# A change to a kernel

A Trainium2 kernel in raw Bass. Each change is traced through the code before it is run; then its result is given, and at the end why.

## The reference

~~~python
import jax, jax.numpy as jnp
from jax import lax
import numpy as np
D_MODEL = 2048
BATCH = 1
SEQ = 512
DEPTH = 1
CHUNK = 64
HEAD_DIM = 64
EPS = 1e-5
A_Q_HEADS = 16
A_KV_HEADS = 4
A_GROUP = A_Q_HEADS // A_KV_HEADS
A_WINDOW = 128
A_PREV_CHUNKS = A_WINDOW // CHUNK - 1
A_WIDTH = A_Q_HEADS * HEAD_DIM
A_KV_WIDTH = A_KV_HEADS * HEAD_DIM
B_HEADS = 16
B_PREV_CHUNKS = 8
B_REL_CLIP = 256
B_WIDTH = B_HEADS * HEAD_DIM
IN_WIDTH = A_WIDTH + 2 * A_KV_WIDTH + 3 * B_WIDTH
D_FF = 4 * D_MODEL
NEG_INF = -1e30
kernel_name = "gated_chunk_hybrid_swa_relbias_encoder"
def rms_norm(x, g):
    xf = x.astype(jnp.float32)
    y = xf * lax.rsqrt(jnp.mean(xf * xf, axis=-1, keepdims=True) + EPS)
    return (y * g.astype(jnp.float32)).astype(x.dtype)
def gather_band(k, n_prev):
    b, s, h, d = k.shape
    nc = s // CHUNK
    kc = k.reshape(b, nc, CHUNK, h, d)
    kp = jnp.pad(kc, ((0, 0), (n_prev, 0), (0, 0), (0, 0), (0, 0)))
    band = jnp.stack([kp[:, j:j + nc] for j in range(n_prev + 1)], axis=2)
    return band.reshape(b, nc, (n_prev + 1) * CHUNK, h, d)
def band_valid(nc, n_prev):
    c = np.arange(nc)[:, None]
    j = np.arange((n_prev + 1) * CHUNK)[None, :]
    return jnp.asarray(c - n_prev + j // CHUNK >= 0)
def band_rel(n_prev):
    i = np.arange(CHUNK)[:, None]
    j = np.arange((n_prev + 1) * CHUNK)[None, :]
    return n_prev * CHUNK + i - j
def chunk_band_attention(q, k, v, n_prev, bias, sinks):
    b, s, hk, g, dh = q.shape
    nc = s // CHUNK
    kw = (n_prev + 1) * CHUNK
    qc = q.reshape(b, nc, CHUNK, hk, g, dh)
    kb = gather_band(k, n_prev)
    vb = gather_band(v, n_prev)
    sc = jnp.einsum('bnqhgd,bnkhd->bnhgqk', qc, kb).astype(jnp.float32) * (dh ** -0.5) + bias
    valid = band_valid(nc, n_prev)[None, :, None, None, None, :]
    sc = jnp.where(valid, sc, NEG_INF)
    if sinks is not None:
        sink = jnp.broadcast_to(sinks.astype(jnp.float32)[None, None, :, :, None, None],
                                sc.shape[:-1] + (1,))
        p = jax.nn.softmax(jnp.concatenate([sc, sink], axis=-1), axis=-1)[..., :kw]
    else:
        p = jax.nn.softmax(sc, axis=-1)
    o = jnp.einsum('bnhgqk,bnkhd->bnqhgd', p.astype(v.dtype), vb)
    return o.reshape(b, s, hk * g * dh)
def alibi_bias():
    slopes = (2.0 ** (-8.0 * np.arange(1, A_Q_HEADS + 1) / A_Q_HEADS)).astype(np.float32)
    dist = np.abs(band_rel(A_PREV_CHUNKS)).astype(np.float32)
    bias = -slopes.reshape(A_KV_HEADS, A_GROUP)[:, :, None, None] * dist[None, None]
    return jnp.asarray(bias)
def rel_pos_bias(table):
    idx = np.clip(band_rel(B_PREV_CHUNKS), -B_REL_CLIP, B_REL_CLIP) + B_REL_CLIP
    return table.astype(jnp.float32)[:, idx][:, None]
def setup_inputs(seed: int = 0) -> dict:
    key = jax.random.key(seed)
    ks = jax.random.split(key, 16)
    f32 = jnp.float32
    def w(k, shape, fan_in):
        return jax.random.normal(k, shape, f32) * (fan_in ** -0.5)
    return {
        "x": jax.random.normal(ks[0], (BATCH, SEQ, D_MODEL), f32),
        "norm_mix_g": 1.0 + 0.05 * jax.random.normal(ks[1], (DEPTH, D_MODEL), f32),
        "w_in": w(ks[2], (DEPTH, D_MODEL, IN_WIDTH), D_MODEL),
        "a_sinks": 0.5 * jax.random.normal(ks[3], (DEPTH, A_KV_HEADS, A_GROUP), f32),
        "b_rel_bias": 0.1 * jax.random.normal(ks[4], (DEPTH, B_HEADS, 2 * B_REL_CLIP + 1), f32),
        "w_branch_a": w(ks[5], (DEPTH, A_WIDTH, D_MODEL), A_WIDTH),
        "w_branch_b": w(ks[6], (DEPTH, B_WIDTH, D_MODEL), B_WIDTH),
        "w_gate": w(ks[7], (DEPTH, D_MODEL, 2 * D_MODEL), D_MODEL),
        "w_out": w(ks[8], (DEPTH, D_MODEL, D_MODEL), D_MODEL),
        "norm_mlp_g": 1.0 + 0.05 * jax.random.normal(ks[9], (DEPTH, D_MODEL), f32),
        "w_mlp_in": w(ks[10], (DEPTH, D_MODEL, D_FF), D_MODEL),
        "w_mlp_out": w(ks[11], (DEPTH, D_FF, D_MODEL), D_FF),
        "norm_final_g": 1.0 + 0.05 * jax.random.normal(ks[12], (D_MODEL,), f32),
    }
def reference(x, norm_mix_g, w_in, a_sinks, b_rel_bias, w_branch_a, w_branch_b, w_gate,
              w_out, norm_mlp_g, w_mlp_in, w_mlp_out, norm_final_g):
    b, s, _ = x.shape
    bias_a = alibi_bias()
    h = x
    for l in range(DEPTH):
        xn = rms_norm(h, norm_mix_g[l])
        proj = xn @ w_in[l]
        o1 = A_WIDTH
        o2 = o1 + A_KV_WIDTH
        o3 = o2 + A_KV_WIDTH
        o4 = o3 + B_WIDTH
        o5 = o4 + B_WIDTH
        q_a = proj[..., :o1].reshape(b, s, A_KV_HEADS, A_GROUP, HEAD_DIM)
        k_a = proj[..., o1:o2].reshape(b, s, A_KV_HEADS, HEAD_DIM)
        v_a = proj[..., o2:o3].reshape(b, s, A_KV_HEADS, HEAD_DIM)
        q_b = proj[..., o3:o4].reshape(b, s, B_HEADS, 1, HEAD_DIM)
        k_b = proj[..., o4:o5].reshape(b, s, B_HEADS, HEAD_DIM)
        v_b = proj[..., o5:].reshape(b, s, B_HEADS, HEAD_DIM)
        att_a = chunk_band_attention(q_a, k_a, v_a, A_PREV_CHUNKS, bias_a, a_sinks[l])
        att_b = chunk_band_attention(q_b, k_b, v_b, B_PREV_CHUNKS,
                                     rel_pos_bias(b_rel_bias[l]), None)
        y_a = att_a @ w_branch_a[l]
        y_b = att_b @ w_branch_b[l]
        gates = jax.nn.sigmoid(xn @ w_gate[l])
        merged = gates[..., :D_MODEL] * y_a + gates[..., D_MODEL:] * y_b
        h = h + merged @ w_out[l]
        hn = rms_norm(h, norm_mlp_g[l])
        u = jnp.square(jax.nn.relu(hn @ w_mlp_in[l]))
        h = h + u @ w_mlp_out[l]
    return rms_norm(h, norm_final_g)
_drawn_inputs = setup_inputs
def setup_inputs(seed=0):
    import zlib
    import numpy as np
    out = dict(_drawn_inputs(seed))
    spreads = {}
    factors = {'norm_mix_g': 4.055, 'a_sinks': 52.776, 'b_rel_bias': 8.0, 'norm_mlp_g': 2.921}
    for name, (base, spread) in spreads.items():
        noise = np.random.default_rng([zlib.crc32(name.encode()), seed]).standard_normal(out[name].shape)
        drawn = base * np.exp(spread * noise) if base else spread * noise
        out[name] = __import__('jax').numpy.asarray(drawn.astype(out[name].dtype))
    for name, factor in factors.items():
        out[name] = (out[name] * factor).astype(out[name].dtype)
    return out
~~~

## The kernel

This version passes the check below. Parts that the changes do not touch are left out, as marked.

~~~python
from contextlib import ExitStack
import numpy as np
import concourse.bass as bass
from concourse import mybir
F32 = mybir.dt.float32
F32R = mybir.dt.float32r
ALU = mybir.AluOpType
ACT = mybir.ActivationFunctionType
AX = mybir.AxisListType
P = 128
D = 2048
SEQ = 512
CHUNK = 64
DH = 64
A_HEADS, A_KV, B_HEADS = 16, 4, 16
HEADS = A_HEADS + B_HEADS
A_WIDTH, A_KVW, B_WIDTH = A_HEADS * DH, A_KV * DH, B_HEADS * DH
REL = 256
D_FF = 4 * D
# ... lines 20 to 22 left out
KB = D // P
TT = SEQ // P
CB = 256
KU = 4
QC = 512
LAND, SPLIT = 4, 2
FC = D_FF // D
# ... lines 30 to 36 stand in the diff
COL0 = {("q", "a"): 0, ("k", "a"): A_WIDTH, ("v", "a"): A_WIDTH + A_KVW,
        ("q", "b"): A_WIDTH + 2 * A_KVW, ("k", "b"): A_WIDTH + 2 * A_KVW + B_WIDTH,
        ("v", "b"): A_WIDTH + 2 * A_KVW + 2 * B_WIDTH}
UNITS1 = KU * len(BLOCKS)
# ... lines 41 to 50 left out
def head_tiles(h):
    out, at = [], 0
    for t in range(TT):
        first = max(0, t - 1) if h < A_HEADS else 0
        n = (t - first + 1) * P
        if h < A_HEADS:
            bank, col = ((4, 0), (4, P), (5, 0), (5, 2 * P))[t]
        else:
            bank, col = ((4, 0), (4, P), (5, 0), (6, 0))[t]
# ... lines 60 to 63 left out
    tiles = head_tiles(h)
    return max(i for i in range(TT) if tiles[i][2] == tiles[t][2]) + 1
PV_BANK = 7
PROBS = sum(n for _, n, _, _, _ in head_tiles(HEADS - 1))
def build(nc, x, norm_mix_g, w_in, a_sinks, b_rel_bias, w_branch_a, w_branch_b, w_gate, w_out,
# ... lines 69 to 71 left out
    out_tiles = out[0].rearrange("(t p) d -> p t d", p=P)
# ... lines 73 to 75 left out
    wout, wup, wdown = rows(w_out), rows(w_mlp_in), rows(w_mlp_out)
    with ExitStack() as ctx:
        def sb(name, shape, dt=F32, into=ctx):
            return into.enter_context(nc.sbuf_tensor(name, shape, dt))
        def sem(name):
            return ctx.enter_context(nc.semaphore(name))
        bank = ctx.enter_context(nc.psum_tensor("bank", [P, 8, 512], F32))
# ... lines 83 to 86 left out
        xn_hi = sb("xn_hi", [P, KB, SEQ], F32R)
        xn_lo = sb("xn_lo", [P, KB, SEQ], F32R)
        side = sb("side", [P, 4096])
# ... lines 90 to 92 left out
        stat = sb("stat", [P, 6, TT])
# ... lines 94 to 110 left out
        at_hi = sb("at_hi", [P, KB, SEQ], F32R)
        at_lo = sb("at_lo", [P, KB, SEQ], F32R)
        gain_row = sb("gain_row", [P, D])
        x_tok = stream[:].rearrange("p (t d) -> p t d", t=TT)
# ... lines 115 to 117 left out
        h_norm = side[:].rearrange("p (s d) -> p s d", s=2)
        first_gain = side[:, 0:D]
# ... lines 120 to 134 left out
        var_ready = sem("var_ready")
        root_ready = sem("root_ready")
        rms_ready = sem("rms_ready")
        normed = sem("normed")
        turned = sem("turned")
        turned_hi = sem("turned_hi")
        turned_lo = sem("turned_lo")
# ... lines 142 to 144 left out
        unit_used = sem("unit_used")
# ... lines 146 to 170 left out
        gain2_landed = sem("gain2_landed")
        gain3_landed = sem("gain3_landed")
        tile_done = sem("tile_done")
        tile_added = sem("tile_added")
# ... lines 175 to 178 left out
        final_ready = sem("final_ready")
        stored = sem("stored")
        B2 = UNITS1 // 4
# ... lines 182 to 190 stand in the diff
        @block.sync
        def _(sp):
            def load(b, u, src, width):
                s = u % LAND
                if not (isinstance(b, int) and b == 0):
                    sp.wait_ge(unit_lo, 4 * b + (u - LAND + 1))
                dst = landing[:, s, :].rearrange("p (k n) -> p k n", n=width)
                sp.dma_start(dst, src).then_inc(unit_landed[s], 16)
# ... lines 199 to 201 left out
            def strip(h):
                if h >= 2:
                    sp.wait_ge(biased, TT * (h - 1))
                if h < A_HEADS:
                    sp.dma_start(strips[:, h % 2, 0:2 * P], alibi_in[h]).then_inc(strip_landed[h % 2], 16)
                else:
                    if h == A_HEADS:
                        sp.wait_ge(rel_stored, 16)
                    row = bass.AP(rel_rows.tensor, (h - A_HEADS) * REL_ROW, [[1, P], [1, STRIP]])
                    sp.dma_start(strips[:, h % 2, :], row).then_inc(strip_landed[h % 2], 16)
            for t in range(TT):
                sp.dma_start(x_tok[:, t, :], x_tiles[:, t, :]).then_inc(x_landed[t], 16)
                if t == 0:
                    sp.dma_start(first_gain, norm_mix_g[0:1, :].partition_broadcast(P)).then_inc(gain1_landed, 16)
            n = 0
            for c, (kind, mixer, i) in enumerate(BLOCKS):
# ... lines 218 to 221 left out
                for u in range(KU):
                    load(c, u, w[:, KU * u:KU * (u + 1), col:col + CB], CB)
                    if c == 0 and u == 0:
                        sp.wait_ge(rel_extended, 1)
                        sp.dma_start(rel_rows, rel_table).then_inc(rel_stored, 16)
# ... lines 227 to 236 left out
            with sp.Fori(0, LOOP2) as i:
                for j in range(2):
                    b = i * PER2 + (B2 + 3 * j)
                    load_branches(b, i * 2 + j)
                    load_block(b + 1, wga, i * (2 * CB) + (2 + j) * CB)
# ... lines 242 to 250 stand in the diff
                                sp.wait_ge(merged, NBR)
                            else:
                                sp.wait_ge(tile_added, TT * (r - 1))
                            sp.dma_start(x_again[:, r % 2], x_tiles[:, :, r * QC:(r + 1) * QC])\
                                .then_inc(x2_landed[r % 2], 16)
                    if q == 0 and u == 6:
                        sp.dma_start(gain_row[:], norm_mlp_g[0:1, :].partition_broadcast(P))\
                            .then_inc(gain2_landed, 16)
# ... lines 259 to 261 left out
            def load_down(b, k):
                for q in range(4):
                    for u in range(8):
# ... lines 265 to 281 stand in the diff
                s = u % SPLIT
                act.wait_ge(unit_landed[u % LAND], 16 * b + 16)
# ... lines 284 to 295 stand in the diff
                pair = bank[:, 2 * (c % 2):2 * (c % 2) + 2, :]
                if kind == "g":
# ... lines 298 to 302 left out
                if kind == "q":
# ... lines 304 to 306 left out
                    if mixer == "a":
                        r = (i % 2) * DH
                        for hh in range(4):
                            src = bank[(hh % 2) * DH:(hh % 2 + 1) * DH, 2 * (c % 2) + hh // 2, :]
                            ins = nc.scalar.activation(q_hi[r:r + DH, hh, :], src, ACT.Copy, scale=DH ** -0.5)
                    else:
                        ins = nc.scalar.activation(q_hi[:, 2 * (i % 2):2 * (i % 2) + 2, :], pair, ACT.Copy,
                                                   scale=DH ** -0.5)
                elif kind == "k":
                    if mixer == "b" and i:
                        act.wait_ge(scores_done, A_HEADS + 4 * (i - 1))
                    ins = nc.scalar.activation(k_hi[:, slot_of(mixer, i)], pair, ACT.Copy)
# ... lines 319 to 360 left out
            def root(t):
                act.wait_ge(var_ready, t + 1)
                nc.scalar.activation(stat[:, 2, t:t + 1], stat[:, 1, t:t + 1], ACT.Sqrt).then_inc(root_ready, 1)
# ... lines 364 to 374 stand in the diff
            split(B2, 0)
            stage(UNITS1 - 2)
# ... lines 377 to 388 left out
            def gates(b, u, s, m, nb):
                act.wait_ge(unit_used, 4 * b + (u + 1))
# ... lines 391 to 421 left out
            merged_part(2)
            for u in range(4):
# ... lines 424 to 430 stand in the diff
                    split(b + u // 4, u % 4)
                    if u == 1 and extra is not None:
                        extra()
                    if u == 2 and prev is not None:
# ... lines 435 to 452 stand in the diff
                                     ACT.Relu).then_inc(relu_done, 1)
                act.wait_ge(sq_done, count + 1)
                nc.scalar.activation(xn_hi[:, 2 * j:2 * j + 2, :].rearrange("p b n -> p (b n)"), relu_sq, ACT.Copy)\
                    .then_inc(hidden_hi, 1)
            def up(b, count, started):
                for j in range(CB_CHUNK):
                    for u in range(4):
                        if j or u > 1 or not started:
                            split(b + j, u)
                        if u == 1 and j:
                            hidden(b + j - 1, j - 1, count + (j - 1))
            def down(b, count):
                for q in range(4):
                    for u in range(8):
                        split(b + 2 * q + u // 4, u % 4)
                        if q == 0 and u == 1:
                            hidden(b - 1, CB_CHUNK - 1, count + (CB_CHUNK - 1))
            up(B4, 0, True)
            with act.Fori(0, FC - 1) as f:
                down(f * 16 + (B4 + 8), f * CB_CHUNK)
# ... lines 473 to 492 stand in the diff
            def step(ins):
                steps[0] += 1
                ins.then_inc(stat_step, 1)
                dve.wait_ge(stat_step, steps[0])
            def split(b, u):
                s = u % SPLIT
                dve.wait_ge(unit_hi, 4 * b + (u + 1))
                nc.vector.tensor_tensor(w_lo[:, s, :], landing[:, u % LAND, :], w_hi[:, s, :].bitcast(F32),
                                        ALU.subtract).then_inc(unit_lo, 1)
            def inverse_rms(t0, t1, quarters, squares_count, roots_count):
                dve.wait_ge(squared, squares_count)
                if quarters > 1:
                    step(nc.vector.tensor_reduce(stat[:, 0, t0:t1], squares[:, t0:t1, 0:quarters], AX.X, ALU.add))
                    total = stat[:, 0, t0:t1]
                else:
                    total = squares[:, t0:t1, 0:1].rearrange("p t o -> p (t o)")
                v, root, r, a, c = (stat[:, k, t0:t1] for k in (1, 2, 3, 4, 5))
                nc.vector.tensor_scalar(v, total, 1.0 / D, EPS, ALU.mult, ALU.add).then_inc(var_ready, 1)
                dve.wait_ge(root_ready, roots_count)
                step(nc.vector.reciprocal(r, root))
                step(nc.vector.tensor_tensor(a, r, r, ALU.mult))
                step(nc.vector.tensor_tensor(c, a, v, ALU.mult))
# ... lines 515 to 527 stand in the diff
                    return
                dve.wait_ge(proj_hi, ready_count(c))
                pair = bank[:, 2 * (c % 2):2 * (c % 2) + 2, :]
                if kind == "q":
                    if mixer == "a":
                        r = (i % 2) * DH
                        for hh in range(4):
                            src = bank[(hh % 2) * DH:(hh % 2 + 1) * DH, 2 * (c % 2) + hh // 2, :]
                            ins = nc.vector.scalar_tensor_tensor(
                                out=q_lo[r:r + DH, hh, :], in0=src, scalar=DH ** -0.5,
                                in1=q_hi[r:r + DH, hh, :].bitcast(F32), op0=ALU.mult, op1=ALU.subtract)
                    else:
                        s = slice(2 * (i % 2), 2 * (i % 2) + 2)
                        ins = nc.vector.scalar_tensor_tensor(
# ... lines 542 to 551 left out
                ins.then_inc(proj_ready, 1)
            def biased_scores(h):
# ... lines 554 to 571 left out
                else:
                    nc.vector.tensor_scalar(neg_max[:], row_max[:], -1.0, None, ALU.mult).then_inc(max_ready, 1)
# ... lines 574 to 579 left out
            def normalise(h):
# ... lines 581 to 588 left out
                for t, (_, n, _, _, at) in enumerate(head_tiles(h)):
                    nc.vector.tensor_scalar(probs[:, at:at + n], probs[:, at:at + n], row_inv[:, t:t + 1], None,
                                            ALU.mult).then_inc(probs_ready, 1)
            def turned_probs(h):
                for t, (first, n, bk, col, _) in enumerate(head_tiles(h)):
                    dve.wait_ge(pt_hi_done, TT * h + bank_end(h, t))
                    nc.vector.tensor_tensor(pt_lo[:, t, first * P:first * P + n], bank[:, bk, col:col + n],
                                            pt_hi[:, t, first * P:first * P + n].bitcast(F32), ALU.subtract)\
                        .then_inc(pt_lo_done, 1)
            dve.wait_ge(rel_landed, 16)
            last = REL + P
# ... lines 600 to 618 stand in the diff
                if head is not None:
# ... lines 620 to 638 left out
            def scaled_a(b, s, nb):
                dve.wait_ge(unit_used, 4 * b + 2)
# ... lines 641 to 681 left out
            for u in range(4):
                split(B2_END + 1, u)
                if u == 1:
                    merge_b(B2_END, 0, NBR - 2)
# ... lines 686 to 705 stand in the diff
                for u in range(8):
                    split(B3 + 2 * q + u // 4, u % 4)
                    if q == 0 and u == 1:
                        merge_b(B2_END + 1, 1, NBR - 1)
# ... lines 710 to 728 stand in the diff
                    out=relu_sq, in0=bank[:, 2 * (j % 4):2 * (j % 4) + 2, :].rearrange("p b n -> p (b n)"),
                    scalar=0.0, in1=relu_z, op0=ALU.max, op1=ALU.mult).then_inc(sq_done, 1)
                dve.wait_ge(hidden_hi, count + 1)
# ... lines 732 to 748 stand in the diff
                        if q == 0 and u == 1:
# ... lines 750 to 784 stand in the diff
                pe.wait_ge(unit_lo, 4 * b + (u + 1))
# ... lines 786 to 788 left out
                for nb in range(2):
                    for k in range(KU):
                        cols = slice(nb * P, (nb + 1) * P)
                        ins = product(bank[:, pair + nb, :], wh[:, k, cols], wl[:, k, cols],
# ... lines 793 to 811 stand in the diff
                if h:
# ... lines 813 to 815 left out
                if mixer == "a":
                    r, qb, kb = (g % 2) * DH, hh, g // 2
                else:
                    r, qb, kb = (hh % 2) * DH, 2 * (g % 2) + hh // 2, hh // 2
                s = slot_of(mixer, g)
                for t, (first, n, bk, col, _) in enumerate(head_tiles(h)):
                    qs, ks = slice(t * P, (t + 1) * P), slice(first * P, first * P + n)
                    ins = product(bank[:, bk, col:col + n], q_hi[r:r + DH, qb, qs], q_lo[r:r + DH, qb, qs],
                                  k_hi[r:r + DH, s, kb, ks], k_lo[r:r + DH, s, kb, ks], True, True)
                ins.then_inc(scores_done, 1)
            def turn_probs(h):
                for t, (_, n, bk, col, at) in enumerate(head_tiles(h)):
                    pe.wait_ge(probs_ready, TT * h + t + 1)
                    for k in range(n // P):
                        ins = nc.tensor.transpose(bank[:, bk, col + k * P:col + (k + 1) * P],
                                                  probs[:, at + k * P:at + (k + 1) * P], identity[:])
                    ins.then_inc(pt_done, 1)
            def times_v(h):
# ... lines 834 to 840 left out
                for j in range(TT):
                    last = min(j + 2, TT) if h < A_HEADS else TT
                    dst = bank[:, PV_BANK, j * P:last * P].rearrange("p (t q) -> p t q", q=P)
                    for part in (pt_hi, pt_lo):
                        ins = nc.tensor.matmul(dst, v_parts[:, s, j, head, :],
                                               part[:, j:last, j * P:(j + 1) * P],
                                               start=j == 0 and part is pt_hi,
                                               stop=j == TT - 1 and part is pt_lo, skip_group_check=True)
# ... lines 849 to 855 stand in the diff
                kind, _, _ = BLOCKS[c]
                if u == 0 and c >= 2:
                    if BLOCKS[c - 2][0] == "g":
# ... lines 859 to 880 left out
            def gate_block(b, pair, left):
                pe.wait_ge(branch_b if pair else branch_a, left)
# ... lines 883 to 893 left out
            for u in range(2):
                features(B2_END + 1, u, 0, KU * u, u == 0, u == 1, at_hi, at_lo)
# ... lines 896 to 902 stand in the diff
                    wh = w_hi[:, s, :].rearrange("p (k n) -> p k n", n=QC)
                    wl = w_lo[:, s, :].rearrange("p (k n) -> p k n", n=QC)
                    if ready is not None:
# ... lines 906 to 920 stand in the diff
                        pe.wait_ge(att_ready, HEADS)
                    if q == 1 and t == 0:
                        pe.wait_ge(branch_b, NBR)
# ... lines 924 to 936 stand in the diff
                    if j >= 4:
                        pe.wait_ge(hidden_lo, count + (j - 3))
                    elif tiles is not None:
# ... lines 940 to 947 stand in the diff
                        if q >= 2:
                            pe.wait_ge(tile_added, tiles + (TT * (q - 2) + t + 1))
                    def ready(u):
                        pe.wait_ge(hidden_lo, count + (u + 1))
                    quarter(b + 2 * q, quad_of(False, q), before, xn_hi, xn_lo, ready if q == 0 else None)
            up(B4, 0, None)
            with pe.Fori(0, FC - 1) as f:
# ... lines 955 to 961 stand in the diff
    return A_HEADS if i == 0 else A_HEADS if i == 1 else A_HEADS + 4 * (i - 1)
# ... lines 963 to 987 left out
~~~

## The check

Each version is built for the chip and then run in the instruction-level simulator with its race detector on. The run must end, and the outputs must be finite and agree with the reference within bounds. A version can fail by a data race, a semaphore race, a deadlock, NaN or inf, wrong values, a read of memory that it has not written, or a refusal by the build. The simulator fills memory that was never written with NaN and refuses most reads of bytes that still belong to an earlier tile. The race detector takes semaphore waits and drains, with what follows from them, as order. Queue order serves between TensorE's matmuls and transposes, except in the row-tile case below; on another engine it does not order a compute instruction's write after an earlier compute instruction's read, whatever the distance. It also counts as data races, when nothing orders them, two engines on one PSUM bank and 32-partition quadrant, reads included; two matmuls from different row tiles of one tiling mode into one bank and quadrant; and two Pool instructions in which different Q7 cores both read or both write the same 16 partitions, the cores being counted from each operand's start partition. A wait on an engine's compute instruction covers its earlier compute instructions. Most reads of SBUF or PSUM bytes last written under another tensor's name are refused, padding included.

## Change 1, to the kernel above

~~~diff
--- before.py
+++ after.py
@@ -30,7 +30,7 @@
 CB_CHUNK = D // CB
 STRIP = 512
 REL_ROW = 640
-BLOCKS = ([("k", "a", 0), ("v", "a", 0), ("q", "a", 0), ("q", "a", 1), ("k", "b", 0), ("q", "a", 2),
+BLOCKS = ([("v", "a", 0), ("k", "a", 0), ("q", "a", 0), ("q", "a", 1), ("k", "b", 0), ("q", "a", 2),
            ("v", "b", 0), ("q", "a", 3), ("g", "a", 0), ("g", "b", 0), ("q", "b", 0)]
           + [(kind, "b", g) for g in (1, 2, 3) for kind in "qkv"]
           + [("g", "a", 1), ("g", "b", 1)])
@@ -182,9 +182,13 @@
         LOOP2, PER2 = 3, 6
         B2_END = B2 + LOOP2 * PER2
         B3 = B2_END + 2
-        B4 = B3 + 8
+        B4 = B3 + 10
         N_BLOCKS1 = len(BLOCKS)
         NBR = D // CB
+        ROUND3 = 3 * (TT - 1) + 2
+        ROUND = 4 * (TT - 1)
+        def turn_bank(second, t, g):
+            return g + (4 * (t % 2) if not second else (4, 4, 0, 4)[t])
         def quad_of(phase3, q):
             return 4 * ((q + 1) % 2) if phase3 else 4 * (q % 2)
         block = ctx.enter_context(nc.Block())
@@ -242,9 +246,10 @@
                     load_block(b + 2, wga, i * (2 * CB) + (D + (2 + j) * CB))
             for j in range(2):
                 load_branches(B2_END + j, NBR - 2 + j)
-            for q in range(4):
+            for q in range(5):
                 for u in range(8):
-                    load(B3 + 2 * q + u // 4, u % 4, wout[:, 2 * u:2 * u + 2, q * QC:(q + 1) * QC], QC)
+                    cols = slice(min(q, 3) * QC, (min(q, 3) + 1) * QC)
+                    load(B3 + 2 * q + u // 4, u % 4, wout[:, 2 * u:2 * u + 2, cols], QC)
                     if u == 5:
                         for r in ((0, 1) if q == 0 else (q + 1,) if q < 3 else ()):
                             if r < 2:
@@ -265,17 +270,22 @@
                         load(b + 2 * q + u // 4, u % 4,
                              wdown[:, bass.ds(k + 2 * u, 2), q * QC:(q + 1) * QC], QC)
             load_up(B4, 0)
-            sp.wait_ge(normed, 2 * TT)
+            sp.wait_ge(normed, 8 * TT)
             sp.dma_start(gain_row[:], norm_final_g.rearrange("(o d) -> o d", o=1).partition_broadcast(P))\
                 .then_inc(gain3_landed, 16)
             with sp.Fori(0, FC - 1) as f:
                 load_down(f * 16 + (B4 + 8), f * KB)
                 load_up(f * 16 + (B4 + 16), f * D + D)
-            load_down(B4 + 16 * (FC - 1) + 8, KB * (FC - 1))
+            last = B4 + 16 * (FC - 1) + 8
+            load_down(last, KB * (FC - 1))
+            for u in range(8):
+                load(last + 8 + u // 4, u % 4, wdown[:, KB * (FC - 1) + 2 * u:KB * (FC - 1) + 2 * u + 2, 3 * QC:], QC)
             for t in range(TT):
-                sp.wait_ge(final_ready, t + 1)
-                sp.dma_start(out_tiles[:, t, :], x_tok[:, t, :]).then_inc(stored, 16)
-            sp.wait_ge(stored, 16 * TT)
+                for half in range(2):
+                    sp.wait_ge(final_ready, 4 * t + 2 * half + 2)
+                    cols = slice(half * D // 2, (half + 1) * D // 2)
+                    sp.dma_start(out_tiles[:, t, cols], x_tok[:, t, cols]).then_inc(stored, 16)
+            sp.wait_ge(stored, 16 * 2 * TT)
         @block.scalar
         def _(act):
             def split(b, u):
@@ -284,12 +294,11 @@
                 if not (isinstance(b, int) and 4 * b + u < SPLIT):
                     act.wait_ge(unit_used, 4 * b + (u - SPLIT + 1))
                 nc.scalar.activation(w_hi[:, s, :], landing[:, u % LAND, :], ACT.Copy).then_inc(unit_hi, 1)
-            def turn_hi(t, first, x_hi, x_lo):
-                for g in range(4):
-                    act.wait_ge(turned, first + 4 * t + g + 1)
-                    src = bank[:, 4 * (t % 2) + g, :].rearrange("p (k s) -> p k s", k=4)
-                    nc.scalar.activation(x_hi[:, 4 * g:4 * g + 4, t * P:(t + 1) * P], src, ACT.Copy)\
-                        .then_inc(turned_hi, 1)
+            def turn_hi(t, g, second, x_hi):
+                act.wait_ge(turned, 16 * second + 4 * t + g + 1)
+                src = bank[:, turn_bank(second, t, g), :].rearrange("p (k s) -> p k s", k=4)
+                nc.scalar.activation(x_hi[:, 4 * g:4 * g + 4, t * P:(t + 1) * P], src, ACT.Copy)\
+                    .then_inc(turned_hi, 1)
             def evacuate(c):
                 kind, mixer, i = BLOCKS[c]
                 act.wait_ge(unit_used, KU * (c + 1))
@@ -364,11 +373,13 @@
             for t in range(TT):
                 mean_square(t)
                 root(t)
-                if t == TT - 1:
+                if t == 2:
                     split(0, 0)
                 if t >= 1:
-                    turn_hi(t - 1, 0, xn_hi, xn_lo)
-            turn_hi(TT - 1, 0, xn_hi, xn_lo)
+                    for g in range(4):
+                        turn_hi(t - 1, g, 0, xn_hi)
+            for g in range(4):
+                turn_hi(TT - 1, g, 0, xn_hi)
             for n in range(1, UNITS1):
                 split(n // 4, n % 4)
                 stage(n - 2)
@@ -424,7 +435,8 @@
                 split(B2_END + 1, u)
                 merged_part(3 + u)
             def sum_squares(q, t):
-                nc.scalar.activation(at_hi[:, TT * q + t, :], x_tok[:, t, q * QC:(q + 1) * QC], ACT.Square,
+                unused = at_hi[:, TT * q + t, :] if q < 3 else side[:, D + (t % 2) * QC:D + (t % 2 + 1) * QC]
+                nc.scalar.activation(unused, x_tok[:, t, q * QC:(q + 1) * QC], ACT.Square,
                                      accum_out=squares[:, t, q:q + 1]).then_inc(squared, 1)
             def out_quarter(b, first_tile, prev, extra=None):
                 for u in range(8):
@@ -435,18 +447,35 @@
                         for t in range(TT):
                             act.wait_ge(tile_added, first_tile + t + 1)
                             sum_squares(prev, t)
+            def last_tiles(first_tile, t0, roots):
+                for t in (t0, t0 + 1):
+                    act.wait_ge(tile_added, first_tile + 3 * TT + t + 1)
+                    sum_squares(3, t)
+                act.wait_ge(var_ready, roots)
+                nc.scalar.activation(stat[:, 2, t0:t0 + 2], stat[:, 1, t0:t0 + 2], ACT.Sqrt).then_inc(root_ready, 1)
             out_quarter(B3, 0, None, lambda: merged_part(NBR - 1))
             for q in range(1, 4):
                 out_quarter(B3 + 2 * q, TT * (q - 1), q - 1)
+            for u in range(8):
+                split(B3 + 8 + u // 4, u % 4)
+                if u == 2:
+                    last_tiles(0, 0, TT + 1)
+                if u == 5:
+                    turn_hi(0, 0, 1, at_hi)
+                    turn_hi(0, 1, 1, at_hi)
+                if u == 6:
+                    turn_hi(0, 2, 1, at_hi)
+                    turn_hi(0, 3, 1, at_hi)
             split(B4, 0)
+            turn_hi(1, 0, 1, at_hi)
+            turn_hi(1, 1, 1, at_hi)
             split(B4, 1)
-            for t in range(TT):
-                act.wait_ge(tile_added, 3 * TT + t + 1)
-                sum_squares(3, t)
-            act.wait_ge(var_ready, TT + 1)
-            nc.scalar.activation(stat[:, 2, :], stat[:, 1, :], ACT.Sqrt).then_inc(root_ready, 1)
-            for t in range(TT):
-                turn_hi(t, 4 * TT, at_hi, at_lo)
+            last_tiles(0, 2, TT + 2)
+            turn_hi(1, 2, 1, at_hi)
+            turn_hi(1, 3, 1, at_hi)
+            for t in (2, 3):
+                for g in range(4):
+                    turn_hi(t, g, 1, at_hi)
             def hidden(b, j, count):
                 act.wait_ge(unit_used, 4 * b + 4)
                 nc.scalar.activation(relu_z, bank[:, 2 * (j % 4):2 * (j % 4) + 2, :].rearrange("p b n -> p (b n)"),
@@ -473,20 +502,18 @@
                 up(f * 16 + (B4 + 16), f * CB_CHUNK + CB_CHUNK, False)
             last = B4 + 16 * (FC - 1) + 8
             tiles_before = 4 * TT + 4 * TT * (FC - 1)
-            for q in range(4):
+            for q in range(5):
                 for u in range(8):
                     split(last + 2 * q + u // 4, u % 4)
                     if q == 0 and u == 1:
                         hidden(last - 1, CB_CHUNK - 1, CB_CHUNK * FC - 1)
-                    if q > 0 and u == 2:
+                    if 0 < q < 4 and u == 2:
                         for t in range(TT):
                             act.wait_ge(tile_added, tiles_before + TT * (q - 1) + t + 1)
                             sum_squares(q - 1, t)
-            for t in range(TT):
-                act.wait_ge(tile_added, tiles_before + 3 * TT + t + 1)
-                sum_squares(3, t)
-            act.wait_ge(var_ready, TT + 2)
-            nc.scalar.activation(stat[:, 2, :], stat[:, 1, :], ACT.Sqrt).then_inc(root_ready, 1)
+                    if q == 4 and u == 2:
+                        last_tiles(tiles_before, 0, TT + 3)
+            last_tiles(tiles_before, 2, TT + 4)
         @block.vector
         def _(dve):
             steps = [0]
@@ -515,13 +542,16 @@
                 step(nc.vector.tensor_scalar(a, c, -0.5, 1.5, ALU.mult, ALU.add))
                 step(nc.vector.tensor_tensor(c, r, a, ALU.mult))
                 return c
-            def turn_lo(t, first, x_hi, x_lo):
-                for g in range(4):
-                    dve.wait_ge(turned_hi, first + 4 * t + g + 1)
-                    src = bank[:, 4 * (t % 2) + g, :].rearrange("p (k s) -> p k s", k=4)
-                    nc.vector.tensor_tensor(x_lo[:, 4 * g:4 * g + 4, t * P:(t + 1) * P], src,
-                                            x_hi[:, 4 * g:4 * g + 4, t * P:(t + 1) * P].bitcast(F32),
-                                            ALU.subtract).then_inc(turned_lo, 1)
+            def turn_lo(t, g, second, x_hi, x_lo):
+                dve.wait_ge(turned_hi, 16 * second + 4 * t + g + 1)
+                src = bank[:, turn_bank(second, t, g), :].rearrange("p (k s) -> p k s", k=4)
+                nc.vector.tensor_tensor(x_lo[:, 4 * g:4 * g + 4, t * P:(t + 1) * P], src,
+                                        x_hi[:, 4 * g:4 * g + 4, t * P:(t + 1) * P].bitcast(F32),
+                                        ALU.subtract).then_inc(turned_lo, 1)
+            def scale(dst, t, g, inverse, gain, done):
+                cols = slice(g * QC, (g + 1) * QC)
+                nc.vector.scalar_tensor_tensor(out=dst[:, cols], in0=x_tok[:, t, cols], scalar=inverse,
+                                               in1=gain[:, cols], op0=ALU.mult, op1=ALU.mult).then_inc(done, 1)
             def evacuate(c):
                 kind, mixer, i = BLOCKS[c]
                 if kind == "g":
@@ -600,19 +630,18 @@
             nc.vector.tensor_copy(rel_table[:, last:REL_ROW],
                                   rel_table[:, last - 1:last].broadcast_to([B_HEADS, REL_ROW - last]))\
                 .then_inc(rel_extended, 1)
-            def normalise_first(t):
+            for t in range(TT):
                 c = inverse_rms(t, t + 1, 1, t + 1, t + 1)
                 if t == 0:
                     dve.wait_ge(gain1_landed, 16)
-                nc.vector.scalar_tensor_tensor(out=x_tok[:, t, :], in0=x_tok[:, t, :], scalar=c, in1=first_gain,
-                                               op0=ALU.mult, op1=ALU.mult).then_inc(normed, 1)
-            for t in range(TT):
-                normalise_first(t)
-                if t == TT - 1:
+                if t == 2:
                     split(0, 0)
-                if t >= 1:
-                    turn_lo(t - 1, 0, xn_hi, xn_lo)
-            turn_lo(TT - 1, 0, xn_hi, xn_lo)
+                for g in range(4):
+                    scale(x_tok[:, t, :], t, g, c, first_gain, normed)
+                    if t >= 1:
+                        turn_lo(t - 1, g, 0, xn_hi, xn_lo)
+            for g in range(4):
+                turn_lo(TT - 1, g, 0, xn_hi, xn_lo)
             for n in range(1, UNITS1 + 1):
                 m = n - 2
                 head = SCORES_AT.index(m) if m in SCORES_AT else None
@@ -686,20 +715,25 @@
                 if u == 3:
                     scaled_a(B2_END + 1, 1, NBR - 1)
                 merged_part(3 + u)
-            def tile_complete(t, quarter, b):
-                if t < TT - 1:
-                    dve.wait_ge(tile_done, (TT - 1) * quarter + (t + 1))
+            def tile_complete(k, tiles, before, b):
+                if k < tiles - 1:
+                    dve.wait_ge(tile_done, before + (k + 1))
                 else:
                     dve.wait_ge(unit_used, 4 * b + 8)
-            def residual(q, t, quarter, b):
-                tile_complete(t, quarter, b)
+            def residual(q, t, before, b):
+                tile_complete(t, TT, before, b)
+                add_tile(q, t)
+            def add_tile(q, t):
                 dst = x_tok[:, t, q * QC:(q + 1) * QC]
                 nc.vector.tensor_tensor(dst, dst, bank[:, quad_of(False, q) + t, :], ALU.add)\
                     .then_inc(tile_added, 1)
-            def residual3(q):
+            def residual3(q, tiles=range(TT)):
                 dve.wait_ge(x2_landed[q % 2], 16 * (q // 2 + 1))
-                for t in range(TT):
-                    tile_complete(t, q, B3 + 2 * q)
+                for t in tiles:
+                    if q < 3:
+                        tile_complete(t, TT, (TT - 1) * q, B3 + 2 * q)
+                    else:
+                        tile_complete(t % 2, 2, (TT - 1) * q + t // 2, B3 + 2 * q + t // 2 * 2)
                     nc.vector.tensor_tensor(x_tok[:, t, q * QC:(q + 1) * QC], x_again[:, q % 2, t, :],
                                             bank[:, quad_of(True, q) + t, :], ALU.add).then_inc(tile_added, 1)
             for q in range(4):
@@ -710,19 +744,47 @@
                         merged_part(NBR - 1)
                     if q > 0 and u == 1:
                         residual3(q - 1)
+            def pieces(t, gs, c):
+                for g in gs:
+                    if 1 <= t <= 2:
+                        dve.wait_ge(turned, 16 + 4 * (t - 1) + g + 1)
+                    scale(h_norm[:, t // 3, :], t, g, c, gain_row, normed)
+            for u in range(8):
+                split(B3 + 8 + u // 4, u % 4)
+                if u == 1:
+                    residual3(3, (0, 1))
+                if u == 2:
+                    c = inverse_rms(0, 2, 4, TT + 14, TT + 1)
+                    dve.wait_ge(gain2_landed, 16)
+                    pieces(0, (0, 1), c[:, 0:1])
+                if u == 3:
+                    pieces(0, (2, 3), c[:, 0:1])
+                if u == 5:
+                    turn_lo(0, 0, 1, at_hi, at_lo)
+                    pieces(1, (0,), c[:, 1:2])
+                    turn_lo(0, 1, 1, at_hi, at_lo)
+                if u == 6:
+                    pieces(1, (1,), c[:, 1:2])
+                    turn_lo(0, 2, 1, at_hi, at_lo)
+                    turn_lo(0, 3, 1, at_hi, at_lo)
+                if u == 7:
+                    pieces(1, (2, 3), c[:, 1:2])
             split(B4, 0)
+            turn_lo(1, 0, 1, at_hi, at_lo)
+            turn_lo(1, 1, 1, at_hi, at_lo)
             split(B4, 1)
-            residual3(3)
-            c = inverse_rms(0, TT, 4, TT + 4 * TT, TT + 1)
-            dve.wait_ge(gain2_landed, 16)
-            for t in range(TT):
-                if t >= 2:
-                    dve.wait_ge(turned, 4 * TT + 4 * (t - 1))
-                nc.vector.scalar_tensor_tensor(out=h_norm[:, t % 2, :], in0=x_tok[:, t, :], scalar=c[:, t:t + 1],
-                                               in1=gain_row[:], op0=ALU.mult, op1=ALU.mult).then_inc(normed, 1)
-                if t >= 1:
-                    turn_lo(t - 1, 4 * TT, at_hi, at_lo)
-            turn_lo(TT - 1, 4 * TT, at_hi, at_lo)
+            residual3(3, (2, 3))
+            c = inverse_rms(2, 4, 4, TT + 16, TT + 2)
+            pieces(2, (0, 1), c[:, 0:1])
+            turn_lo(1, 2, 1, at_hi, at_lo)
+            pieces(2, (2,), c[:, 0:1])
+            turn_lo(1, 3, 1, at_hi, at_lo)
+            pieces(2, (3,), c[:, 0:1])
+            for g in range(4):
+                pieces(3, (g,), c[:, 1:2])
+                turn_lo(2, g, 1, at_hi, at_lo)
+            for g in range(4):
+                turn_lo(3, g, 1, at_hi, at_lo)
             def hidden(j, count):
                 dve.wait_ge(relu_done, count + 1)
                 nc.vector.scalar_tensor_tensor(
@@ -732,17 +794,17 @@
                 nc.vector.tensor_tensor(xn_lo[:, 2 * j:2 * j + 2, :].rearrange("p b n -> p (b n)"), relu_sq,
                                         xn_hi[:, 2 * j:2 * j + 2, :].rearrange("p b n -> p (b n)").bitcast(F32),
                                         ALU.subtract).then_inc(hidden_lo, 1)
-            def up(b, count, started, quarter):
+            def up(b, count, started, before):
                 for j in range(CB_CHUNK):
                     for u in range(4):
                         if j or u > 1 or not started:
                             split(b + j, u)
                         if u == 1 and j:
                             hidden(j - 1, count + (j - 1))
-                        if u == 1 and not j and quarter is not None:
+                        if u == 1 and not j and before is not None:
                             for t in range(TT):
-                                residual(3, t, quarter + 3, b - 2)
-            def down(b, count, quarter):
+                                residual(3, t, before + 3 * (TT - 1), b - 2)
+            def down(b, count, before):
                 for q in range(4):
                     for u in range(8):
                         split(b + 2 * q + u // 4, u % 4)
@@ -750,35 +812,54 @@
                             hidden(CB_CHUNK - 1, count + (CB_CHUNK - 1))
                         if q > 0 and u == 1:
                             for t in range(TT):
-                                residual(q - 1, t, quarter + (q - 1), b + 2 * (q - 1))
+                                residual(q - 1, t, before + (TT - 1) * (q - 1), b + 2 * (q - 1))
             up(B4, 0, True, None)
             with dve.Fori(0, FC - 1) as f:
-                down(f * 16 + (B4 + 8), f * CB_CHUNK, f * 4 + 4)
-                up(f * 16 + (B4 + 16), f * CB_CHUNK + CB_CHUNK, False, f * 4 + 4)
+                down(f * 16 + (B4 + 8), f * CB_CHUNK, f * ROUND + ROUND3)
+                up(f * 16 + (B4 + 16), f * CB_CHUNK + CB_CHUNK, False, f * ROUND + ROUND3)
             last = B4 + 16 * (FC - 1) + 8
-            down(last, CB_CHUNK * (FC - 1), 4 * FC)
-            for t in range(TT):
-                residual(3, t, 4 * FC + 3, last + 6)
-            c = inverse_rms(0, TT, 4, TT + 8 * TT, TT + 2)
-            dve.wait_ge(gain3_landed, 16)
-            for t in range(TT):
-                nc.vector.scalar_tensor_tensor(out=x_tok[:, t, :], in0=x_tok[:, t, :], scalar=c[:, t:t + 1],
-                                               in1=gain_row[:], op0=ALU.mult, op1=ALU.mult)\
-                    .then_inc(final_ready, 1)
+            before = ROUND3 + ROUND * (FC - 1)
+            down(last, CB_CHUNK * (FC - 1), before)
+            def finish(t, gs, c):
+                for g in gs:
+                    scale(x_tok[:, t, :], t, g, c, gain_row, final_ready)
+            for u in range(8):
+                split(last + 8 + u // 4, u % 4)
+                if u == 1:
+                    for t in (0, 1):
+                        tile_complete(t, 2, before + 3 * (TT - 1), last + 6)
+                        add_tile(3, t)
+                if u == 2:
+                    c = inverse_rms(0, 2, 4, TT + 16 + 14, TT + 3)
+                    dve.wait_ge(gain3_landed, 16)
+                if u in (3, 4, 5, 6):
+                    finish((u - 3) // 2, (0, 1) if u % 2 else (2, 3), c[:, (u - 3) // 2:(u - 3) // 2 + 1])
+            for t in (2, 3):
+                tile_complete(t - 2, 2, before + 3 * (TT - 1) + 1, last + 8)
+                add_tile(3, t)
+            c = inverse_rms(2, 4, 4, TT + 16 + 16, TT + 4)
+            for t in (2, 3):
+                finish(t, range(4), c[:, t - 2:t - 1])
         @block.tensor
         def _(pe):
             def product(dst, a_hi, a_lo, b_hi, b_lo, start, stop, **kw):
                 nc.tensor.matmul(dst, a_hi, b_hi, start=start, stop=False, **kw)
                 nc.tensor.matmul(dst, a_hi, b_lo, start=False, stop=False, **kw)
                 return nc.tensor.matmul(dst, a_lo, b_hi, start=False, stop=stop, **kw)
-            def turn(t, first, src):
-                pe.wait_ge(normed, first // 4 + t + 1)
-                for g in range(4):
-                    if t >= 2 or first:
-                        if t >= 2:
-                            pe.wait_ge(turned_lo, first + 4 * (t - 2) + g + 1)
+            def turn(t, gs, second, src):
+                for g in gs:
+                    pe.wait_ge(normed, 16 * second + 4 * t + g + 1)
+                    if second:
+                        if t in (1, 3):
+                            pe.wait_ge(turned_lo, 16 + 4 * (1 if t == 3 else 0) + g + 1)
+                        if t == 2:
+                            pe.wait_ge(tile_added, 4 * TT)
+                        if t == 0:
+                            pe.wait_ge(tile_added, 3 * TT)
+                    elif t >= 2:
+                        pe.wait_ge(turned_lo, 4 * (t - 2) + g + 1)
                     for k in range(4):
-                        ins = nc.tensor.transpose(bank[:, 4 * (t % 2) + g, k * P:(k + 1) * P],
+                        ins = nc.tensor.transpose(bank[:, turn_bank(second, t, g), k * P:(k + 1) * P],
                                                   src[:, (4 * g + k) * P:(4 * g + k + 1) * P], identity[:])
                     ins.then_inc(turned, 1)
             def features(b, u, pair, k0, first, last, x_hi, x_lo):
@@ -793,19 +874,20 @@
                                       x_hi[:, k0 + k, :], x_lo[:, k0 + k, :],
                                       first and k == 0, last and k == KU - 1)
                 ins.then_inc(unit_used, 1)
-            def values(b, u, pair):
+            def values(b, u, pair, tiles=range(TT)):
                 pe.wait_ge(unit_lo, 4 * b + (u + 1))
                 s = u % SPLIT
                 wh = w_hi[:, s, :].rearrange("p (k n) -> p k n", n=CB)
                 wl = w_lo[:, s, :].rearrange("p (k n) -> p k n", n=CB)
-                for k in range(KU):
-                    for t in range(TT):
+                for t in tiles:
+                    for k in range(KU):
                         cols = slice(t * P, (t + 1) * P)
                         kb = KU * u + k
                         dst = bank[:, pair + t // 2, (t % 2) * CB:(t % 2 + 1) * CB]
                         ins = product(dst, xn_hi[:, kb, cols], xn_lo[:, kb, cols], wh[:, k, :], wl[:, k, :],
                                       kb == 0 and t % 2 == 0, kb == KB - 1, skip_group_check=True)
-                ins.then_inc(unit_used, 1)
+                if t == TT - 1:
+                    ins.then_inc(unit_used, 1)
             def scores(h):
                 mixer, g = ("a", h // 4) if h < A_HEADS else ("b", (h - A_HEADS) // 4)
                 hh = h % 4
@@ -849,7 +931,7 @@
                 ins.then_inc(pv_done, 1)
             pe.wait_ge(const_landed, 32)
             for t in range(TT):
-                turn(t, 0, x_tok[:, t, :])
+                turn(t, range(4), 0, x_tok[:, t, :])
             pe.wait_ge(turned_lo, 4 * TT)
             for n in range(UNITS1):
                 c, u = n // KU, n % KU
@@ -896,7 +978,7 @@
             pe.wait_ge(branch_b, NBR - 1)
             for u in range(2):
                 features(B2_END + 1, 2 + u, 2, KB // 2 + KU * u, u == 0, u == 1, at_hi, at_lo)
-            def quarter(b, first_bank, before, x_hi, x_lo, ready=None):
+            def quarter(b, first_bank, before, x_hi, x_lo, ready=None, tiles=range(TT), after=None):
                 for u in range(8):
                     pe.wait_ge(unit_lo, 4 * b + (u + 1))
                     s = u % SPLIT
@@ -906,15 +988,17 @@
                         ready(u)
                     for k in range(2):
                         kb = 2 * u + k
-                        for t in range(TT):
+                        for t in tiles:
                             if kb == 0:
                                 before(t)
                             cols = slice(t * P, (t + 1) * P)
                             ins = product(bank[:, first_bank + t, :], x_hi[:, kb, cols], x_lo[:, kb, cols],
                                           wh[:, k, :], wl[:, k, :], kb == 0, kb == KB - 1)
-                            if kb == KB - 1 and t < TT - 1:
+                            if kb == KB - 1 and t != tiles[-1]:
                                 ins.then_inc(tile_done, 1)
                     ins.then_inc(unit_used, 1)
+                    if after is not None:
+                        after(u)
             def before3(q):
                 def wait(t):
                     if q == 0 and t == 0:
@@ -924,13 +1008,17 @@
                     if q >= 2:
                         pe.wait_ge(tile_added, TT * (q - 2) + t + 1)
                 return wait
-            for q in range(4):
+            for q in range(3):
                 quarter(B3 + 2 * q, quad_of(True, q), before3(q), xn_hi, xn_lo,
                         (lambda u: pe.wait_ge(merged_lo, u + 1)) if q == 0 else None)
-            for t in range(TT):
-                if t < 2:
-                    pe.wait_ge(tile_added, 4 * TT)
-                turn(t, 4 * TT, h_norm[:, t % 2, :])
+            quarter(B3 + 6, quad_of(True, 3), before3(3), xn_hi, xn_lo, None, (0, 1))
+            def turn_first_tiles(u):
+                for at, t, gs in ((3, 0, (0, 1)), (4, 0, (2, 3)), (6, 1, (0, 1)), (7, 1, (2, 3))):
+                    if u == at:
+                        turn(t, gs, 1, h_norm[:, 0, :])
+            quarter(B3 + 8, quad_of(True, 3), before3(3), xn_hi, xn_lo, None, (2, 3), turn_first_tiles)
+            turn(2, range(4), 1, h_norm[:, 0, :])
+            turn(3, range(4), 1, h_norm[:, 1, :])
             pe.wait_ge(turned_lo, 8 * TT)
             def up(b, count, tiles):
                 for j in range(CB_CHUNK):
@@ -940,8 +1028,8 @@
                         pe.wait_ge(tile_added, tiles + 2 * TT + 2 * j + 2)
                     for u in range(4):
                         features(b + j, u, 2 * (j % 4), KU * u, u == 0, u == 3, at_hi, at_lo)
-            def down(b, count, tiles):
-                for q in range(4):
+            def down(b, count, tiles, quarters=range(4)):
+                for q in quarters:
                     def before(t, q=q):
                         if q < 2 and t % 2 == 0:
                             pe.wait_ge(hidden_lo, count + (5 + 2 * q + t // 2))
@@ -955,7 +1043,12 @@
                 tiles = f * (4 * TT) + 4 * TT
                 down(f * 16 + (B4 + 8), f * CB_CHUNK, tiles)
                 up(f * 16 + (B4 + 16), f * CB_CHUNK + CB_CHUNK, tiles)
-            down(B4 + 16 * (FC - 1) + 8, CB_CHUNK * (FC - 1), 4 * TT * FC)
+            last = B4 + 16 * (FC - 1) + 8
+            down(last, CB_CHUNK * (FC - 1), 4 * TT * FC, range(3))
+            def before_last(t):
+                pe.wait_ge(tile_added, 4 * TT * FC + TT + t + 1)
+            quarter(last + 6, quad_of(False, 3), before_last, xn_hi, xn_lo, None, (0, 1))
+            quarter(last + 8, quad_of(False, 3), before_last, xn_hi, xn_lo, None, (2, 3))
 def last_scores_before_q(mixer, i):
     if mixer == "a":
         return 4 * (i - 1) if i >= 2 else 0
~~~

### Trace

1. Hunks in order.
   - `BLOCKS` swaps the first `v` and `k`. `B4` becomes `B3 + 10`. New `ROUND3`, `ROUND` and `turn_bank` appear.
   - SP: a fifth `wout` pass; the wait for the gain_row reload becomes `normed` 8*TT; an extra `wdown` pass; half-row output stores.
   - ACT: `turn_hi` per group; `split(0, 0)` at t == 2; q = 3 squares write their unused output to `side`; `last_tiles` works on tile pairs.
   - DVE: `turn_lo` and `scale` per group; `tile_complete` with explicit bases; `pieces`; `finish`.
   - PE: `turn` per group; `values` with t outer; `quarter` with `tiles` and `after`.

2. Does the swap or the new `values` loop break accumulation? Block 0 uses banks 0 and 1. Tile 0, kb 0 starts bank 0 and clears its bits, and tile 1, kb 0 has start False on clear bits in other columns, so it overwrites. Tiles 2 and 3 do the same in bank 1. The Trainium skill's PSUM page allows one clearing matmul per bank and quadrant with disjoint columns. Later units only add. Default `tiles` ends at 3, so `unit_used` still rises once per unit. PE first waits `turned_lo` 16, which frees the banks. `ready_count`, `SCORES_AT` and the v evacuation are left out; the printed uses index `BLOCKS[c]` and c % 2.

3. First norm. `normed` now rises 16 times. `turn(t, g)` waits 4t+g+1: t=0, g=0 waits 1; t=3, g=3 waits 16. Banks are 4*(t%2)+g, reused at t=2 after `turned_lo` g+1 and at t=3 after 4+g+1. Could the interleave lock? DVE at t=2 needs `squared` 3, and ACT reaches `mean_square(2)` after `turn_hi(0, *)`, fed by PE from `normed` 1..4. `split(0, 0)` follows `root(2)` on ACT and `inverse_rms` on DVE, so neither blocks the other. The unused output of `mean_square` is on a left-out line, so whether it meets `w_hi` at t=3 cannot be read here.

4. Phase 3 unit numbers. `BLOCKS` has 22 entries: B2=22, B2_END=40, B3=42, B4=52. SP, ACT and DVE all walk blocks 42..51, and PE takes quarters 42, 44, 46, 48 (tiles 0,1) and 50 (tiles 2,3). `min(q, 3)` repeats the same columns. x_again loads stop at q < 3.

5. `tile_done`: three quarters give 9, the pair (0,1) gives 10 and the pair (2,3) gives 11, which is `ROUND3`. `residual3(3, (0, 1))` waits 10, then unit_used 4*48+8. Tiles 2 and 3 wait 11, then 4*50+8. The loop bases are 12f+11, q adds 3(q-1), and `up` adds 9, so the f=0 waits begin at 12 and each round supplies 12. The last `before` is 11+36=47, and its halves wait 57 and 58. These agree.

6. Banks in the second turn. `quad_of(True, q)` gives 4,0,4,0. Turn 0 writes banks 4..7 after `tile_added` 12, when `residual3(2)` is done. Turn 1 reuses them group by group after `turned_lo` 17..20. Turn 2 writes banks 0..3 after `tile_added` 16. Turn 3 writes 4..7 after `turned_lo` 21..24. Each `turned_lo` follows `turned_hi`, so both readers are covered. While turn 0 runs, the remaining products use banks 2 and 3.

7. Does the mixed schedule in block 50 deadlock?
   - DVE at u=1 adds tiles 0 and 1. ACT at u=2 sees `tile_added` 13 and 14, and squares reach 4+12+2=18=TT+14. `var_ready` 5 comes from DVE after its split 2, whose unit_hi is already given.
   - Pieces (0; 0,1) come at u=2 and (0; 2,3) at u=3, before PE needs them after units 3 and 4.
   - ACT split 5 needs only units through 3; then `turn_hi(0, 0)` needs `turned` 17, given after unit 3. At u=6, `turned` 19 and 20 come after unit 4, which needs no later split.
   - After unit 6, PE wants `normed` 21 and 22 and `turned_lo` 17 and 18, all issued by DVE in u=5 and u=6. After unit 7 it wants 23 and 24, and 19 and 20, also issued.
   - Then `split(B4, 0)`, `turn_hi(1, 0)` and `turn_hi(1, 1)` use `turned` 21 and 22. `split(B4, 1)` needs unit 7 of the last pass, which precedes turn(1, (2, 3)). No cycle.

8. The rest: `pieces(2)` waits `turned` 21..24; PE turn 2 needs `normed` 25..28. `pieces(3, g)` precedes `turn_lo(2, g)`, and turn 3 waits `normed` 29+g and `turned_lo` 21+g, already issued. DVE's `turn_lo(3, g)` follows.

9. `side` reuse. `h_norm[:, 0]` is columns 0..2047 and `h_norm[:, 1]` is 2048..4095. Are old reads ordered before the writes? The declaration of `x_again` is left out; its shape would fill `side`. `pieces(0)` follows `squared` 18, which follows `tile_added` 14 and so DVE's read for q=2. Rewriting piece g for t=1 and t=2 waits on the transpose of the earlier tile. ACT writes columns 2048..3071, for t=0,1 after those tiles' residual reads. Its second writes there, t=2,3, follow `var_ready` 5, itself after `squared` 18. `pieces(3)` follows `squared` 20, which covers ACT's writes and the last x_again reads.

10. at_hi in turn 0: the earlier unused squares there are ordered through `squared` and `var_ready` 5. Phase 3 products read xn, not at. The gain_row reload waits `normed` 32, the last piece. Vector writes of `stat` go to columns 0:2, then 2:4, and `step` orders each dependent read.

11. Final phase. last=108, extra blocks 116 and 117. `before_last` waits 64+4+t+1, which frees banks 4..7 from q=1. `last_tiles` waits `tile_added` 77..80; squares are 34 and 36, `var_ready` 7 and 8, and roots match. `finish` gives four counts per tile; stores wait 4t+2half+2, from 2 to 16. In-place scaling waits for ACT's squares. Eight stores of 16 meet `16 * 2 * TT`. ACT reaches its wait at u=2 after DVE could add at u=1, so no cycle.

12. Forecast: every printed count closes. The riskiest new access is the single-buffer `h_norm[:, 0, :]`, rewritten while PE transposes it; `dve.wait_ge(turned, 16 + 4 * (t - 1) + g + 1)` closes it. The residual doubt is left-out buffer placement around the earlier `split(0, 0)` and the code that depends on the `BLOCKS` order. A pass is expected.

Verdict before the run: it passes the check (chance of passing: 84 in 100).

### Result

The version passed the check.

## Why change 1 passed

A near version gave wrong values:

~~~text
output 0 (1, 512, 2048): relative error 5.699e-01 (under 2e-2 is asked for); farthest at (0, 67, 1696): 2.5748188495635986 for -2.969743013381958
~~~

From that version to this one:

~~~diff
--- before.py
+++ after.py
@@ -436,5 +436,6 @@
                 merged_part(3 + u)
             def sum_squares(q, t):
-                nc.scalar.activation(at_hi[:, TT * q + t, :], x_tok[:, t, q * QC:(q + 1) * QC], ACT.Square,
+                unused = at_hi[:, TT * q + t, :] if q < 3 else side[:, D + (t % 2) * QC:D + (t % 2 + 1) * QC]
+                nc.scalar.activation(unused, x_tok[:, t, q * QC:(q + 1) * QC], ACT.Square,
                                      accum_out=squares[:, t, q:q + 1]).then_inc(squared, 1)
             def out_quarter(b, first_tile, prev, extra=None):
~~~

The easiest break is the discarded output of `sum_squares`. `last_tiles(0, 2, TT + 2)` now runs after `turn_hi(0, 3, 1, at_hi)`. That turn filled `at_hi` blocks 12 to 15, columns 0 to 127, with tile 0's normalised features.

With the near version's `at_hi[:, TT * q + t, :]`, the q = 3 squares of tiles 2 and 3 write blocks 14 and 15 over all 512 columns. They destroy tile 0's high parts there before `up` reads them. Both writes are on ACT. DVE's read in `turn_lo(0, 3, 1, at_hi, at_lo)` comes before the `tile_added` counts 15 and 16 that those squares wait for. So likely no race was left to report, only wrong values. The message fits: its farthest element is token 67, inside tile 0. Tile 1's group 3 is turned after the squares. In the old order all squares came before every second-norm turn.

Now `side[:, D + (t % 2) * QC:D + (t % 2 + 1) * QC]` takes the q = 3 output: columns 2048 to 3071, in `h_norm` slot 1. `pieces(3, ...)` writes that slot only after `squared` reaches 20. If `x_again` fills `side` in printed index order (its declaration is left out), its unread tiles 2 and 3 of that slot start at column 3072. The rule comes from the code: a discarded output must not cover live data.

On a chip. No chip run of this version is shown, and a pass in the simulator leaves that open.

The trace in hindsight. The forecast was right. Step 9 decided it: it showed that the new destination in `side` is free, ordered by `tile_added`, `var_ready` and `squared`. Step 10 looked at the earlier squares in `at_hi`, but the trace never asked what a q = 3 square there would overwrite once tile 0 had been turned. Step 12 named the rewrite of `h_norm[:, 0, :]` as riskiest instead. Steps 2, 3 and 9 rested partly on left-out lines: the uses of `BLOCKS`, the output of `mean_square`, and the layout of `x_again`. The pass settles those doubts for this check only.

To carry over. When a reordering moves a reduction past the first writes of a result buffer, check whether the reduction's discarded elementwise output still lands in that buffer; queue order and waits can leave such an overwrite free of races and still wrong.
